# A change to a kernel

A Trainium2 kernel in raw Bass. Each change is traced through the code before it is run; then its result is given, and at the end why.

## The inputs

From the reference program:

~~~python
D_MODEL = 1024
BATCH = 1
SEQ = 256
DEPTH = 2
N_HEADS = 16
N_KV_HEADS = 4
HEAD_DIM = D_MODEL // N_HEADS
KV_GROUP = N_HEADS // N_KV_HEADS
QKV_DIM = (N_HEADS + 2 * N_KV_HEADS) * HEAD_DIM
SCALE = HEAD_DIM ** -0.5
GRID_W = 64
ROPE_THETA = 10000.0
ROPE_AXIS_DIM = HEAD_DIM // 2
Q_BLOCK = 128
WINDOW = 128
N_MIXERS = 2
N_REL_BUCKETS = 32
REL_MAX_DIST = 128
N_GROUPS = 4
EXPERTS_PER_GROUP = 4
N_EXPERTS = N_GROUPS * EXPERTS_PER_GROUP
TOP_K_IN_GROUP = 2
D_EXPERT = D_MODEL // 2
NORM_EPS = 1e-6
NEG_INF = -1e30
kernel_name = 'hybrid_axial_window_gqa_hier_moe_encoder'
_drawn_inputs = setup_inputs
def setup_inputs(seed: int = 0) -> dict:
    key = jax.random.key(seed)
    ks = jax.random.split(key, 16)
    f32 = jnp.float32
    nrm = lambda k, shape, scale: jax.random.normal(k, shape, f32) * scale
    return {
        'x': nrm(ks[0], (BATCH, SEQ, D_MODEL), 1.0),
        'ln_mix': 1.0 + nrm(ks[1], (DEPTH, D_MODEL), 0.02),
        'w_qkv': nrm(ks[2], (DEPTH, D_MODEL, QKV_DIM), D_MODEL ** -0.5),
        'q_norm': 1.0 + nrm(ks[3], (DEPTH, HEAD_DIM), 0.02),
        'k_norm': 1.0 + nrm(ks[4], (DEPTH, HEAD_DIM), 0.02),
        'w_o': nrm(ks[5], (DEPTH, N_HEADS * HEAD_DIM, D_MODEL), (N_HEADS * HEAD_DIM) ** -0.5),
        'rel_bias': nrm(ks[6], (N_HEADS, N_REL_BUCKETS), 0.5),
        'sinks': nrm(ks[7], (DEPTH // N_MIXERS, N_HEADS), 0.5),
        'ln_ffn': 1.0 + nrm(ks[8], (DEPTH, D_MODEL), 0.02),
        'w_group': nrm(ks[9], (DEPTH, D_MODEL, N_GROUPS), D_MODEL ** -0.5),
        'w_expert': nrm(ks[10], (DEPTH, D_MODEL, N_EXPERTS), D_MODEL ** -0.5),
        'w1': nrm(ks[11], (DEPTH, N_EXPERTS, D_MODEL, D_EXPERT), D_MODEL ** -0.5),
        'w3': nrm(ks[12], (DEPTH, N_EXPERTS, D_MODEL, D_EXPERT), D_MODEL ** -0.5),
        'w2': nrm(ks[13], (DEPTH, N_EXPERTS, D_EXPERT, D_MODEL), D_EXPERT ** -0.5),
    }
def setup_inputs(seed=0):
    import zlib
    import numpy as np
    out = dict(_drawn_inputs(seed))
    spreads = {}
    factors = {'ln_mix': 8.0, 'q_norm': 3.485, 'k_norm': 8.0, 'sinks': 8.0}
    for name, (base, spread) in spreads.items():
        noise = np.random.default_rng([zlib.crc32(name.encode()), seed]).standard_normal(out[name].shape)
        drawn = base * np.exp(spread * noise) if base else spread * noise
        out[name] = __import__('jax').numpy.asarray(drawn.astype(out[name].dtype))
    for name, factor in factors.items():
        out[name] = (out[name] * factor).astype(out[name].dtype)
    return out
~~~

## The kernel

This version passes the check below. Parts that the changes do not touch are left out, as marked.

~~~python
from contextlib import ExitStack
import concourse.bass as bass
import numpy as np
from concourse import mybir
F32 = mybir.dt.float32
I32 = mybir.dt.int32
ALU = mybir.AluOpType
ACT = mybir.ActivationFunctionType
AX = mybir.AxisListType.X
P = 128
D = 1024
SEQ = 256
TT = SEQ // P
KB = D // P
DEPTH = 2
HEADS, KV_HEADS, HD = 16, 4, 64
NQ, NKV = HEADS * HD, KV_HEADS * HD
SCALE = HD ** -0.5
EPS = 1e-6
NEG = -1e30
WINDOW = 128
BUCKETS = 32
GROUPS, PER_GROUP = 4, 4
# ... lines 24 to 27 left out
SLOTS = 32
ROUNDS = P // SLOTS
QUARTERS = 4
UNIT = 4096
LOGITS = GROUPS + EXPERTS
REL = 2 * SEQ
STEPS = 2 * TT
SLICES = 2 * STEPS
DUOS = 2 * SLICES
def shape_constants():
    i = np.arange(P)
    ident = np.eye(P, dtype=np.float32)
    before = (i[:, None] < i[None, :]).astype(np.float32)
    slot = np.broadcast_to(np.arange(SLOTS, dtype=np.float32), (P, SLOTS))
    place_no = slot + np.float32(1.0)
    group = np.broadcast_to(np.arange(EXPERTS, dtype=np.float32) // PER_GROUP, (P, EXPERTS))
    half = HD // 4
# ... lines 45 to 52 left out
    nb = BUCKETS // 2
# ... lines 54 to 61 left out
def encoder(nc, x, ln_mix, w_qkv, q_norm, k_norm, w_o, rel_bias, sinks, ln_ffn, w_group, w_expert,
            w1, w3, w2, table, spread, out):
    with ExitStack() as ctx:
        def sb(name, shape, dt=F32):
            return ctx.enter_context(nc.sbuf_tensor(name, shape, dt))
        def sem(name):
            return ctx.enter_context(nc.semaphore(name))
        x_sb = sb("x_sb", [P, TT, D])
        ring = sb("ring", [P, 6, UNIT])
        attw = sb("attw", [P, 5, UNIT])
        work = sb("work", [P, UNIT])
        TABLE = table.shape[1]
        consts = sb("consts", [P, TABLE])
        ones = sb("ones", [P, P])
        ropet = sb("ropet", [P, 2, 2, TT, HD])
        wr = sb("wr", [P, KB, LOGITS])
# ... lines 78 to 84 stand in the diff
        ps = ctx.enter_context(nc.psum_tensor("ps", [P, 8, 512], F32))
        bias_dram = nc.dram_tensor("bias_rows", (HEADS, REL), F32, kind="Internal").ap()
        o = 0
        ident, o = consts[:, o:o + P], o + P
        flip, o = consts[:, o:o + P], o + P
        before, o = consts[:, o:o + P], o + P
# ... lines 91 to 103 left out
        wo = attw[:, 3:5, :].rearrange("p u f -> p (u f)").rearrange("p (b f) -> p b f", b=KB)
        def odd_w13(which, kh):
            return w13_view(attw[:, 2 * which + kh, :])
        def odd_w2(kh):
            return ring_w2(1) if kh else w2_view(attw[:, 4, :])
        vv = attw[:, 0, 0:512].rearrange("p (t c) -> p t c", t=TT)
# ... lines 110 to 124 stand in the diff
        rel_rows = work[0:HEADS, 128:128 + BUCKETS]
        rel_t = posm[0:BUCKETS + 1, 0, :]
        xg = work[:, 0:2048].rearrange("p (k c) -> p k c", k=KB)
# ... lines 128 to 130 left out
        ropet_flat = ropet.rearrange("p w c t d -> p (w c t d)")
        pg = ropet_flat[:, 0:256].rearrange("p (t e s) -> p t e s", t=TT, e=PER_GROUP)
        pc = ropet_flat[:, 256:384].rearrange("p (t e s) -> p t e s", t=TT, e=2)
# ... lines 134 to 143 stand in the diff
        wkv_landed = [sem(f"wkv_landed{kh}") for kh in range(2)]
        wq_landed = [sem(f"wq_landed{a}") for a in range(2)]
        wo_landed = sem("wo_landed")
        even_landed = [sem(f"even_landed{u}") for u in range(5)]
        odd_landed = [sem(f"odd_landed{u}") for u in range(5)]
        last_landed = sem("last_landed")
        bias_written, out_written = sem("bias_written"), sem("out_written")
# ... lines 151 to 159 stand in the diff
        wo_done, attn_added = sem("wo_done"), sem("attn_added")
        logits_done, exp_in, exp_out, sel_ready = sem("logits_done"), sem("exp_in"), sem("exp_out"), sem("sel_ready")
# ... lines 162 to 185 left out
        extra = [MoeSems(f"x{L}_", 1) for L in range(DEPTH)]
        extra_landed = [sem(f"extra_landed{L}") for L in range(DEPTH)]
        SMALL = 16 * 5
        first_banks = (6, 7, 5, 4)
# ... lines 190 to 195 stand in the diff
        block = ctx.enter_context(nc.Block())
        @block.sync
        def _(sp):
            def load_wqkv(L, u):
                c = (NQ, 0, 512)[u]
                src = w_qkv[L].rearrange("(k p) f -> p k f", p=P)[:, :, c:c + 512]
                if u == 0:
                    for kh in range(2):
                        sp.dma_start(wqkv[u][:, 4 * kh:4 * kh + 4, :], src[:, 4 * kh:4 * kh + 4, :]).then_inc(wkv_landed[kh], 16)
                else:
                    sp.dma_start(wqkv[u], src).then_inc(wq_landed[u - 1], 16)
# ... lines 207 to 210 left out
            def load_unit(L, pair, u, landed, dst=None):
                view = (w1v, w3v, w2v)[u // 2]
                if dst is None:
                    dst = ring_w2(u % 2) if u >= 4 else ring_w13(u // 2, u % 2)
                for e in range(2):
                    sp.dma_start(dst[:, e], view[L, pair, u % 2, e]).then_inc(landed, 16)
# ... lines 217 to 240 left out
            sp.dma_start(x_sb[:, 0, :], xv[:, 0, :]).then_inc(x_landed[0], 16)
            sp.dma_start(gain_rows[0:DEPTH * KB, :], ln_mix.rearrange("l (k p) -> (l k) p", p=P)).then_inc(turn_landed, 16)
            sp.dma_start(rel_rows, rel_bias).then_inc(turn_landed, 16)
            sp.dma_start(x_sb[:, 1, :], xv[:, 1, :]).then_inc(x_landed[1], 16)
            load_wqkv(0, 0)
            load_wqkv(0, 1)
            sp.wait_ge(bias_copied, 1)
            sp.dma_start(bias_dram, bias_rows).then_inc(bias_written, 16)
# ... lines 249 to 252 left out
            load_unit(0, 0, 5, last_landed)
            for L in range(DEPTH):
# ... lines 255 to 260 stand in the diff
                load_odd(L, 1, (3, 4))
                for i in range(PAIRS - 1):
                    load_over(L, i)
                if L + 1 < DEPTH:
                    sp.wait_ge(main.w13_used, 4 * n - 3)
                    load_wqkv(L + 1, 0)
                    sp.wait_ge(main.w13_used, 4 * n - 2)
                    load_wqkv(L + 1, 1)
                    sp.wait_ge(main.w13_used, 4 * n - 1)
                    load_wqkv(L + 1, 2)
                    sp.wait_ge(main.w13_used, 4 * n)
                    sp.wait_ge(main.w2_used, 3 * n - 2)
                    for a in range(2):
                        load_wo(L + 1, a)
                with sp.If(more_rounds(sp, L) > 0):
                    with sp.Fori(0, ROUNDS - 1) as r:
                        with sp.Fori(0, PAIRS) as i:
                            sp.wait_ge(extra[L].w2_used, r * (3 * PAIRS) + 3 * i + 1)
                            for u in range(6):
                                load_unit(L, i, u, extra_landed[L])
                    sp.wait_ge(extra[L].scattered, (ROUNDS - 1) * PAIRS)
                if L + 1 < DEPTH:
# ... lines 283 to 290 stand in the diff
                else:
                    sp.wait_ge(moe_out_act, 2 * DEPTH)
                sp.dma_start(out.rearrange("b (t p) d -> p (b t) d", p=P)[:, tt, :],
                             x_sb[:, tt, :]).then_inc(out_written, 16)
            sp.wait_ge(out_written, 16 * TT)
        @block.gpsimd
        def _(pool):
# ... lines 298 to 300 left out
            for L in range(DEPTH):
                for w, g in enumerate((q_norm, k_norm)):
                    pool.dma_start(gqk[:, L, w, :], g[L:L + 1, :].broadcast_to([P, HD])).then_inc(small_landed, 16)
            pool.dma_start(sink[:, :], sinks.broadcast_to([P, HEADS])).then_inc(small_landed, 16)
            load_router(0)
# ... lines 306 to 318 stand in the diff
                tile = bass.AP(tensor=bias_dram.tensor, offset=start, ap=[[1, P], [REL, 2], [1, SEQ]])
                pool.dma_start(bias_sb[b], tile).then_inc(bias_landed[b], 16)
        @block.scalar
        def _(act):
# ... lines 323 to 326 left out
            def square_x(n):
                for tt in range(TT):
                    if n == 0:
                        act.wait_ge(x_landed[tt], 16)
                    elif n % 2:
                        act.wait_ge(attn_added, 4 * (n // 2) + 2 * tt + 2)
# ... lines 333 to 335 left out
                    if tt:
                        act.wait_ge(squared, TT * n + tt)
# ... lines 338 to 397 stand in the diff
                act.wait_ge(rstd_ready, 2 * L + 2)
                for tt in range(TT):
                    act.wait_ge(seeded, TT * L + tt + 1)
                    act.activation(x_sb[:, tt, :], x_sb[:, tt, :], ACT.Copy, scale=rstd[:, tt:tt + 1]).then_inc(x_scaled, 1)
                for n in range(2):
                    act.wait_ge(exp_in, 2 * L + n + 1)
                    if n == 0:
                        act.activation(rt[8][:, 0:TT * GROUPS], rt[8][:, 0:TT * GROUPS], ACT.Exp).then_inc(exp_out, 1)
                    else:
                        act.activation(rt[9][:, 0:TT], rt[9][:, 0:TT], ACT.Exp).then_inc(exp_out, 1)
# ... lines 408 to 432 left out
        def _(dve):
            steps = [0]
            def step(ins):
                steps[0] += 1
                ins.then_inc(dve_step, 1)
                dve.wait_ge(dve_step, steps[0])
# ... lines 439 to 441 left out
            dve.tensor_copy(gains.rearrange("p n k -> p (n k)"), ps[:, 0, 0:2 * DEPTH * KB]).then_inc(gains_ready, 1)
            dve.tensor_copy(rel_t[0:BUCKETS, :], ps[0:BUCKETS, 0, 64:64 + HEADS]).then_inc(gains_ready, 1)
            dve.wait_ge(gains_ready, 2)
            def make_rotary_tables():
                dve.wait_ge(small_landed, SMALL)
                dve.wait_ge(table_landed, 16)
                for w in range(2):
                    g = gqk[:, 0, w, :].rearrange("p (a f s) -> p a f s", a=2, f=2)
                    for tt in range(TT):
                        for f in range(2):
                            dve.tensor_tensor(ropet[:, w, 0, tt, :].rearrange("p (a f s) -> p a f s", a=2, f=2)[:, :, f, :],
                                              g[:, :, f, :], rope_raw[:, 0, tt], ALU.mult)
                            ins = dve.scalar_tensor_tensor(
# ... lines 455 to 467 stand in the diff
                    for kh in range(2):
                        dve.wait_ge(xt_done, 4 * n + 2 * tt + kh + 1)
                        g = gains[:, n // 2 + DEPTH * (n % 2), 4 * kh:4 * kh + 4].unsqueeze(2).broadcast_to([P, 4, P])
                        dve.tensor_tensor(xT[:, 4 * kh:4 * kh + 4, P * tt:P * tt + P],
                                          ps[:, 4 + 2 * tt + kh, :].rearrange("p (k q) -> p k q", k=4), g,
                                          ALU.mult).then_inc(xt_copied, 1)
            def head_norm(L, g):
# ... lines 475 to 530 stand in the diff
                for h in range(2):
                    ins = dve.tensor_tensor_reduce(prob[:, b, h, :], bank[:, h, :], bias_sb[b][:, h, :], SCALE,
                                                   sink[:, h0 + h:h0 + h + 1], ALU.add, ALU.max, mx[:, u % 2, h:h + 1])
                step(ins)
                step(dve.tensor_tensor(sd[:, u % 2, :], sink[:, h0:h0 + 2], mx[:, u % 2, :], ALU.subtract))
                dve.tensor_scalar(nb[:, u % 2, :], mx[:, u % 2, :], -1.0, None, ALU.mult).then_inc(max_ready, 1)
            def duo_scale(L, u):
                dve.wait_ge(exp_done, DUOS * L + u + 1)
                total = sm[:, u % 2, :]
                if L == 1:
                    step(dve.tensor_tensor(rs[:, u % 2, :], total, se[:, u % 2, :], ALU.add))
                    total = rs[:, u % 2, :]
                step(dve.reciprocal(rc[:, u % 2, :], total))
                for h in range(2):
                    ins = dve.tensor_scalar(prob[:, u % 4, h, :], prob[:, u % 4, h, :], rc[:, u % 2, h:h + 1], None, ALU.mult)
# ... lines 546 to 555 stand in the diff
                                              by_tile(5, 8))
            oh1, sel, eg, e12 = by_tile(6, E), by_tile(7, E), by_tile(8, GROUPS), rt[9][:, 0:TT]
# ... lines 558 to 560 left out
            def choose(L):
# ... lines 562 to 566 left out
                for vals, top, at in ((lg8, top_g, at_g), (lm, top_e, at_e)):
                    for tt in range(TT):
                        ins = dve.max(top[:, tt, :], vals[:, tt, :])
                    step(ins)
                    for tt in range(TT):
                        ins = dve.max_index(at[:, tt, :], top[:, tt, :], vals[:, tt, :])
                    step(ins)
                    if vals is lg8:
                        for tt in range(TT):
                            ins = dve.tensor_scalar(off[:, tt, :], group_no, at[:, tt, 0:1], NEG, ALU.not_equal, ALU.mult)
                        step(ins)
                        step(dve.tensor_tensor(lm, le, off, ALU.add))
                for tt in range(TT):
                    ins = dve.tensor_scalar(oh1[:, tt, :], slot_no[:, 0:E], at_e[:, tt, 0:1], None, ALU.is_equal)
                step(ins)
                for tt in range(TT):
                    ins = dve.scalar_tensor_tensor(sel[:, tt, :], slot_no[:, 0:E], at_e[:, tt, 1:2], oh1[:, tt, :],
# ... lines 584 to 627 left out
            def moe_pair(L, m, R, i, group, j, first=False, last=False):
# ... lines 629 to 645 left out
                for tt in range(TT):
                    for e in range(2):
                        to, of = SLOTS * (2 * tt + e), SLOTS * (2 * e + tt)
                        ins = dve.tensor_copy(y_sb[to:to + SLOTS, 0:512], ps[of:of + SLOTS, 4, :])
# ... lines 650 to 661 left out
            for L in range(DEPTH):
                copy_xt(2 * L, 0)
                mean_square(2 * L)
                copy_xt(2 * L, 1)
                inverse_rms(2 * L)
# ... lines 667 to 687 stand in the diff
                copy_xt(2 * L + 1, 1)
                inverse_rms(2 * L + 1)
# ... lines 690 to 695 left out
                with dve.If(more_rounds(dve, L) > 0):
                    m = extra[L]
                    dve.wait_ge(main.scattered, PAIRS * (L + 1))
                    with dve.Fori(0, ROUNDS - 1) as r:
                        dve.tensor_scalar(posm[:, :, :], posm[:, :, :], -float(SLOTS), None, ALU.add).then_inc(m.pg_built, 1)
# ... lines 701 to 709 left out
        def _(pe):
            def turn_x(n, only=None):
                for tt in range(TT) if only is None else [only]:
                    if n == 0:
                        pe.wait_ge(x_landed[tt], 16)
                    elif n % 2:
                        pe.wait_ge(attn_added, 4 * (n // 2) + 2 * tt + 2)
                    elif tt == 0:
                        pe.wait_ge(moe_out_dve, n)
                    else:
                        pe.wait_ge(moe_out_act, n)
                    for kh in range(2):
                        for k in range(4):
                            c = (4 * kh + k) * P
                            last = pe.transpose(ps[:, 4 + 2 * tt + kh, P * k:P * k + P], x_sb[:, tt, c:c + P], ident)
                        last.then_inc(xt_done, 1)
# ... lines 726 to 729 left out
            pe.transpose(ps[0:BUCKETS, 0, 64:64 + HEADS], rel_rows, ident[0:HEADS, 0:HEADS]).then_inc(gains_turned, 1)
            branched = []
            for L in range(DEPTH):
                order = ident if L == 0 else flip
                turn_x(2 * L)
                if L == 0:
                    pe.wait_ge(gains_ready, 2)
# ... lines 737 to 785 stand in the diff
                                             qT[HD * c:HD * c + HD, a, tt, 2 * jj + h, :],
                                             kT[HD * c:HD * c + HD, a, :], start=True, stop=True,
                                             tile_position=(HD * c, 0))
                            if h:
# ... lines 790 to 844 stand in the diff
                        last = pe.matmul(ps[:, 2 * tt + half, :], ident, x_sb[:, tt, 512 * half:512 * half + 512], start=True, stop=True)
# ... lines 846 to 848 left out
                for tt in range(TT):
                    pe.wait_ge(xt_copied, 8 * L + 6 + 2 * tt)
# ... lines 851 to 857 left out
                E = EXPERTS
# ... lines 859 to 861 left out
                def gather(m, q, bank):
                    room = ps[:, bank, :].rearrange("p (k e t s) -> p k e t s", k=2, e=PER_GROUP, t=TT)
# ... lines 864 to 992 left out
~~~

## The check

Each version is built for the chip and then run in the instruction-level simulator with its race detector on. The run must end, and the outputs must be finite and agree with the reference within bounds. A version can fail by a data race, a semaphore race, a deadlock, NaN or inf, wrong values, a read of memory that it has not written, or a refusal by the build. The simulator fills memory that was never written with NaN and refuses most reads of bytes that still belong to an earlier tile. The race detector takes semaphore waits and drains, with what follows from them, as order. Queue order serves between TensorE's matmuls and transposes, except in the row-tile case below; on another engine it does not order a compute instruction's write after an earlier compute instruction's read, whatever the distance. It also counts as data races, when nothing orders them, two engines on one PSUM bank and 32-partition quadrant, reads included; two matmuls from different row tiles of one tiling mode into one bank and quadrant; and two Pool instructions in which different Q7 cores both read or both write the same 16 partitions, the cores being counted from each operand's start partition. A wait on an engine's compute instruction covers its earlier compute instructions. Most reads of SBUF or PSUM bytes last written under another tensor's name are refused, padding included.

## Change 1, to the kernel above

~~~diff
--- before.py
+++ after.py
@@ -78,7 +78,7 @@
         gqk = sb("gqk", [P, DEPTH, 2, HD])
         gains = sb("gains", [P, 2 * DEPTH, KB])
         sink = sb("sink", [P, HEADS])
-        stat = sb("stat", [P, 71])
+        stat = sb("stat", [P, 95])
         posm = sb("posm", [P, TT, EXPERTS])
         comb = sb("comb", [P, TT, EXPERTS])
         flag = sb("flag", [P, DEPTH], I32)
@@ -110,15 +110,14 @@
         kT = attw[:, 0, 512:1024].rearrange("p (a t) -> p a t", a=2)
         qn = attw[:, 0, 1024:2048].rearrange("p (b c) -> p b c", b=2)
         kn = attw[:, 0, 2048:2560].rearrange("p (t c) -> p t c", t=TT)
-        pT = [attw[:, 0, o:o + 1024].rearrange("p (c t q) -> p c t q", c=2, t=TT) for o in (2048, 1024)]
+        pT = [attw[:, 0, o:o + 1024].rearrange("p (c t q) -> p c t q", c=2, t=TT) for o in (2048, 3072)]
         qT = attw[:, 1, 0:2048].rearrange("p (a t j q) -> p a t j q", a=2, t=TT, j=4)
         prob = attw[:, 1, 2048:4096].rearrange("p (b h k) -> p b h k", b=4, h=2)
         xT = work[:, 0:2048].rearrange("p (k t) -> p k t", k=KB)
         oT = work[:, 0:2048].rearrange("p (b t) -> p b t", b=KB)
         t0, t1, t2, sq = (work[:, 2048 + 512 * n:2560 + 512 * n] for n in range(4))
         square_dump = work[:, 2048:3072]
-        bias_sb = [room.rearrange("p (h k) -> p h k", h=2) for room in
-                   (attw[:, 0, 3072:3584], attw[:, 0, 3584:4096], ropet.rearrange("p w c t d -> p (w c t d)"), t2)]
+        bias_sb = [ring[:, 5, 512 * b:512 * b + 512].rearrange("p (h k) -> p h k", h=2) for b in range(4)]
         bias_rows = work[0:HEADS, 3072:3584]
         spread_sb = work[0:BUCKETS + 1, 3584:4096]
         gain_rows = work[0:2 * DEPTH * KB, 0:128]
@@ -134,10 +133,11 @@
         pcT = ropet_flat[:, 384:512]
         rt = [work[:, 2048 + 64 * n:2112 + 64 * n] for n in range(14)]
         top_at = work[:, 3840:3840 + 8 * 2 * TT].bitcast(mybir.dt.uint32)
-        ssq, ms, root, rstd = stat[:, 0:2], stat[:, 2:4], stat[:, 4:6], stat[:, 6:8]
+        ssq, ms, rstd = stat[:, 0:2], stat[:, 2:4], stat[:, 6:8]
         ms_r2 = stat[:, 8:10]
-        hs, hm, hr, hrq = (stat[:, 10 + 8 * n:18 + 8 * n] for n in range(4))
-        mx, nb, sm, sd, se, rc, rs = (stat[:, 42 + 4 * n:46 + 4 * n].rearrange("p (b h) -> p b h", b=2) for n in range(7))
+        hs, hm, hr = (stat[:, 10 + 8 * n:18 + 8 * n] for n in range(3))
+        q_scale = stat[:, 63:95].rearrange("p (t h) -> p t h", t=TT)
+        mx, nb, sm, sd, se, rc, rs = (stat[:, 34 + 4 * n:38 + 4 * n].rearrange("p (b h) -> p b h", b=2) for n in range(7))
         x_landed = [sem(f"x_landed{tt}") for tt in range(TT)]
         table_landed, small_landed = sem("table_landed"), sem("small_landed")
         turn_landed, spread_landed, wr_landed = sem("turn_landed"), sem("spread_landed"), sem("wr_landed")
@@ -151,9 +151,10 @@
         bias_landed = [sem(f"bias_landed{b}") for b in range(4)]
         consts_set, gains_turned, gains_ready = sem("consts_set"), sem("gains_turned"), sem("gains_ready")
         bias_made, bias_copied, rope_ready = sem("bias_made"), sem("bias_copied"), sem("rope_ready")
-        squared, ms_ready, root_ready, rstd_ready = sem("squared"), sem("ms_ready"), sem("root_ready"), sem("rstd_ready")
+        squared, ms_ready, ms_log, rstd_ready = sem("squared"), sem("ms_ready"), sem("ms_log"), sem("rstd_ready")
         xt_done, xt_copied = sem("xt_done"), sem("xt_copied")
-        qkv_done, sq_done, hms_ready, hroot_ready = sem("qkv_done"), sem("sq_done"), sem("hms_ready"), sem("hroot_ready")
+        qkv_done, sq_done, hms_ready, hms_log, hroot_ready = (sem("qkv_done"), sem("sq_done"), sem("hms_ready"), sem("hms_log"),
+                                                              sem("hroot_ready"))
         qkn_ready, turned, turn_copied = sem("qkn_ready"), sem("turned"), sem("turn_copied")
         scored, max_ready, exp_done, p_ready = sem("scored"), sem("max_ready"), sem("exp_done"), sem("p_ready")
         pt_done, pt_copied, pv_done, o_copied = sem("pt_done"), sem("pt_copied"), sem("pv_done"), sem("o_copied")
@@ -190,6 +191,10 @@
         w1v = w1.rearrange("l (q e) (h k p) f -> l q h e p k f", e=2, h=2, p=P)
         w3v = w3.rearrange("l (q e) (h k p) f -> l q h e p k f", e=2, h=2, p=P)
         w2v = w2.rearrange("l (q e) (h k p) f -> l q h e p k f", e=2, h=2, p=P)
+        def duo_place(u):
+            step, b = divmod(u, 4)
+            a, tt = divmod(step, 2)
+            return tt, 8 * a + 4 * (b % 2) + 2 * (b // 2)
         def more_rounds(eng, L):
             eng.wait_ge(flag_ready, L + 1)
             return eng.value_load(flag[0:1, L:L + 1], min_val=0, max_val=1)
@@ -255,6 +260,9 @@
                 n = PAIRS * (L + 1)
                 sp.wait_ge(qkv_done, 6 * (L + 1))
                 load_odd(L, 1, (2,))
+                if L:
+                    sp.wait_ge(max_ready, DUOS * (L + 1))
+                    load_unit(L, 0, 5, last_landed)
                 sp.wait_ge(pv_done, SLICES * (L + 1))
                 load_odd(L, 1, (0, 1))
                 sp.wait_ge(wo_done, 4 * (L + 1))
@@ -283,8 +291,6 @@
                     load_even(L + 1, 0, range(3))
                     sp.wait_ge(bias_landed[3], 16)
                     load_even(L + 1, 0, range(3, 5))
-                    sp.wait_ge(bias_landed[3], 16 * STEPS)
-                    load_unit(L + 1, 0, 5, last_landed)
             for tt in range(TT):
                 if tt == 0:
                     sp.wait_ge(moe_out_dve, 2 * DEPTH)
@@ -306,13 +312,10 @@
             pool.wait_ge(logits_done, 1)
             load_router(1)
             pool.wait_ge(bias_written, 16)
-            pool.wait_ge(qkv_done, 6 * (DEPTH - 1) + 2)
-            pool.wait_ge(qkn_ready, 6 * (DEPTH - 1))
+            pool.wait_ge(qkv_done, 6 * (DEPTH - 1) + 1)
             for u in range(DUOS):
-                s, b = divmod(u, 4)
-                tt, a = divmod(s, 2)
-                c, jj = b % 2, b // 2
-                h = 8 * a + 4 * c + 2 * jj
+                b = u % 4
+                tt, h = duo_place(u)
                 if u >= 4:
                     pool.wait_ge(max_ready, DUOS + u - 3)
                 start = h * REL + P - P * tt
@@ -338,60 +341,81 @@
                     act.activation(square_dump, x_sb[:, tt, :], ACT.Square,
                                    accum_out=ssq[:, tt:tt + 1]).then_inc(squared, 1)
                 act.wait_ge(ms_ready, n + 1)
-                act.activation(root, ms, ACT.Sqrt).then_inc(root_ready, 1)
+                act.activation(ms, ms, ACT.Ln).then_inc(ms_log, 1)
+                act.wait_ge(ms_log, n + 1)
+                act.activation(rstd, ms, ACT.Exp, scale=-0.5).then_inc(rstd_ready, 1)
             for L in range(DEPTH):
+                act.preload_act_table_set("natural_log_exp_and_others")
                 square_x(2 * L)
                 if L == 0:
                     act.wait_ge(bias_made, 1)
                     act.copy(bias_rows, ps[0:HEADS, 3, 0:REL]).then_inc(bias_copied, 1)
-                for g in range(6):
-                    nh = KV_HEADS if g < 2 else 8
+                def square_heads(g):
+                    w = KV_HEADS * HD if g < 2 else 512
                     act.wait_ge(qkv_done, 6 * L + g + 1)
-                    if g == 0:
-                        act.wait_ge(rstd_ready, 2 * L + 1)
-                    if L == 0 and g == 0:
-                        act.wait_ge(bias_written, 16)
                     if 6 * L + g:
                         act.wait_ge(hms_ready, 6 * L + g)
-                    act.activation(sq[:, 0:nh * HD], ps[:, g, 0:nh * HD], ACT.Square).then_inc(sq_done, 1)
+                    act.activation(sq[:, 0:w], ps[:, g, 0:w], ACT.Square).then_inc(sq_done, 1)
+                def inverse_head_rms(g):
+                    nh = KV_HEADS if g < 2 else 8
                     act.wait_ge(hms_ready, 6 * L + g + 1)
-                    act.activation(hr[:, 0:nh], hm[:, 0:nh], ACT.Sqrt).then_inc(hroot_ready, 1)
-                    if g == 3:
-                        act.wait_ge(turned, 5 * L + 1)
-                        act.copy(kT.rearrange("p a t -> p (a t)"), ps[:, 6, :]).then_inc(turn_copied, 1)
-                    if g == 4:
-                        act.wait_ge(turned, 5 * L + 2)
-                        act.copy(qT[:, 0, 0].rearrange("p j q -> p (j q)"), ps[:, 7, :]).then_inc(turn_copied, 1)
-                act.wait_ge(consts_set, 1)
-                act.activation(stat[:, 70:71], ones[:, 0:1], ACT.Exp)
+                    act.activation(hm[:, 0:nh], hm[:, 0:nh], ACT.Ln).then_inc(hms_log, 1)
+                    act.wait_ge(hms_log, 6 * L + g + 1)
+                    act.activation(hr[:, 0:nh], hm[:, 0:nh], ACT.Exp, scale=-0.5).then_inc(hroot_ready, 1)
+                def copy_k():
+                    act.wait_ge(turned, 5 * L + 1)
+                    act.copy(kT.rearrange("p a t -> p (a t)"), ps[:, 6, :]).then_inc(turn_copied, 1)
                 def copy_q(n):
                     a, tt = divmod(n, 2)
                     act.wait_ge(turned, 5 * L + 2 + n)
-                    act.copy(qT[:, a, tt].rearrange("p j q -> p (j q)"), ps[:, 7 - n % 2, :]).then_inc(turn_copied, 1)
-                copy_q(1)
-                copy_q(2)
+                    act.copy(qT[:, a, tt].rearrange("p j q -> p (j q)"),
+                             ps[:, (7, 6, 4, 5)[n], :]).then_inc(turn_copied, 1)
+                def exps(u):
+                    act.wait_ge(max_ready, DUOS * L + u + 1)
+                    if u >= 4:
+                        act.wait_ge(pt_done, DUOS * L + u - 3)
+                    tt, h0 = duo_place(u)
+                    for h in range(2):
+                        src, scale = ((ps[:, u % 4, 256 * h:256 * h + 256], q_scale[:, tt, h0 + h:h0 + h + 1]) if L == 0 else
+                                      (prob[:, u % 4, h, :], 1.0))
+                        last = act.activation(prob[:, u % 4, h, :], src, ACT.Exp, bias=nb[:, u % 2, h:h + 1],
+                                              scale=scale, accum_out=sm[:, u % 2, h:h + 1])
+                    if L == 1:
+                        last = act.activation(se[:, u % 2, :], sd[:, u % 2, :], ACT.Exp)
+                    last.then_inc(exp_done, 1)
                 def copy_probs(u):
                     v, c = divmod(u, 2)
                     act.wait_ge(pt_done, DUOS * L + u + 1)
                     if v >= 2:
                         act.wait_ge(pv_done, SLICES * L + v - 1)
                     act.copy(pT[v % 2][:, c],
-                             ps[:, 4 + u % 2, :].rearrange("p (t q) -> p t q", t=TT)).then_inc(pt_copied, 1)
-                for u in range(DUOS):
-                    act.wait_ge(max_ready, DUOS * L + u + 1)
-                    if u >= 4:
-                        act.wait_ge(pt_done, DUOS * L + u - 3)
-                    for h in range(2):
-                        src, scale = (ps[:, u % 4, 256 * h:256 * h + 256], SCALE) if L == 0 else (prob[:, u % 4, h, :], 1.0)
-                        last = act.activation(prob[:, u % 4, h, :], src, ACT.Exp, bias=nb[:, u % 2, h:h + 1],
-                                              scale=scale, accum_out=sm[:, u % 2, h:h + 1])
-                    if L == 1:
-                        last = act.activation(se[:, u % 2, :], sd[:, u % 2, :], ACT.Exp)
-                    last.then_inc(exp_done, 1)
-                    if u == 0:
+                             ps[:, 6, :].rearrange("p (t q) -> p t q", t=TT)).then_inc(pt_copied, 1)
+                for g in range(4):
+                    if L == 0 and g == 0:
+                        act.wait_ge(bias_written, 16)
+                    square_heads(g)
+                    if g == 3:
+                        copy_k()
+                    inverse_head_rms(g)
+                copy_q(0)
+                exps(0)
+                copy_q(1)
+                exps(1)
+                square_heads(4)
+                exps(2)
+                copy_probs(0)
+                inverse_head_rms(4)
+                for u in range(3, DUOS):
+                    exps(u)
+                    if u == 7:
+                        square_heads(5)
+                    copy_probs(u - 2)
+                    if u == 5:
+                        copy_q(2)
+                    if u == 7:
+                        inverse_head_rms(5)
+                    if u == 9:
                         copy_q(3)
-                    if u >= 2:
-                        copy_probs(u - 2)
                 copy_probs(DUOS - 2)
                 copy_probs(DUOS - 1)
                 square_x(2 * L + 1)
@@ -455,13 +479,11 @@
                                 ropet[:, w, 1, tt, :].rearrange("p (a f s) -> p a f s", a=2, f=2)[:, :, f, :],
                                 g[:, :, 1 - f, :], -1.0 if f == 0 else 1.0, rope_raw[:, 1, tt], ALU.mult, ALU.mult)
                 ins.then_inc(rope_ready, 1)
-                dve.wait_ge(rope_ready, 1)
+                step(dve.tensor_tensor(gqk[:, 1, 1, :], gqk[:, 1, 1, :], gqk[:, 1, 0, :], ALU.mult))
             def mean_square(n):
                 dve.wait_ge(squared, TT * (n + 1))
                 dve.tensor_scalar(ms, ssq, 1.0 / D, EPS, ALU.mult, ALU.add).then_inc(ms_ready, 1)
             def inverse_rms(n):
-                dve.wait_ge(root_ready, n + 1)
-                dve.reciprocal(rstd, root).then_inc(rstd_ready, 1)
                 dve.wait_ge(rstd_ready, n + 1)
             def copy_xt(n, only=None):
                 for tt in range(TT) if only is None else [only]:
@@ -475,56 +497,68 @@
                 tt, part = g % 2, g // 2
                 nh = KV_HEADS if part == 0 else 8
                 w = nh * HD
+                heads = lambda ap: ap[:, 0:w].rearrange("p (h d) -> p h d", h=nh)
+                by_j = lambda ap: ap[:, 0:w].rearrange("p (c j d) -> p c j d", j=4, c=2)
+                shaped = by_j if part else heads
+                raw = ps[:, g, :]
+                if part == 0:
+                    dst = kn[:, tt, :].rearrange("p (h d) -> p h d", h=nh)
+                else:
+                    slot = 2 * (part - 1) + tt
+                    dst = qn[:, slot % 2, :].rearrange("p (j c d) -> p c j d", j=4, c=2)
+                def rotate(src):
+                    which = 0 if part else 1
+                    C, S = ropet[:, which, 0, tt, :], ropet[:, which, 1, tt, :]
+                    dve.tensor_tensor(heads(t1), heads(src), C.unsqueeze(1).broadcast_to([P, nh, HD]), ALU.mult)
+                    split = lambda ap: ap[:, 0:w].rearrange("p (h a f s) -> p h a f s", h=nh, a=2, f=2)
+                    Sf = S.rearrange("p (a f s) -> p a f s", a=2, f=2)
+                    for f in range(2):
+                        for a in range(2):
+                            ins = dve.tensor_tensor(split(t2)[:, :, a, f, :], split(src)[:, :, a, 1 - f, :],
+                                                    Sf[:, a, f, :].unsqueeze(1).broadcast_to([P, nh, HD // 4]), ALU.mult)
+                    step(ins)
+                    if part and slot >= 2:
+                        dve.wait_ge(turned, 5 * L + slot)
+                    dve.tensor_tensor(dst, shaped(t1), shaped(t2), ALU.add).then_inc(qkn_ready, 1)
+                if part and L == 0:
+                    dve.wait_ge(qkv_done, 6 * L + g + 1)
+                    dve.wait_ge(qkn_ready, 6 * L + g)
+                    rotate(raw)
                 dve.wait_ge(sq_done, 6 * L + g + 1)
                 step(dve.tensor_reduce(hs[:, 0:nh], sq[:, 0:w].rearrange("p (h d) -> p h d", h=nh), AX, ALU.add))
                 dve.tensor_scalar(hm[:, 0:nh], hs[:, 0:nh], ms_r2[:, tt:tt + 1], EPS, ALU.mult, ALU.add).then_inc(hms_ready, 1)
                 dve.wait_ge(hroot_ready, 6 * L + g + 1)
-                step(dve.reciprocal(hrq[:, 0:nh], hr[:, 0:nh]))
-                step(dve.tensor_scalar(hs[:, 0:nh], hrq[:, 0:nh], rstd[:, tt:tt + 1], None, ALU.mult))
-                heads = lambda ap: ap[:, 0:w].rearrange("p (h d) -> p h d", h=nh)
-                step(dve.tensor_tensor(heads(t0), heads(ps[:, g, :]), hs[:, 0:nh].unsqueeze(2).broadcast_to([P, nh, HD]), ALU.mult))
-                if g == 5:
-                    duo_max(L, 0)
-                if part == 0:
-                    dve.wait_ge(qkv_done, 6 * L + 2)
-                    dve.tensor_scalar(vv[:, tt, :], ps[:, g, 256:512], rstd[:, tt:tt + 1], None, ALU.mult)
-                    dst = kn[:, tt, :].rearrange("p (h d) -> p h d", h=nh)
-                    shaped = lambda ap: ap[:, 0:w].rearrange("p (h d) -> p h d", h=nh)
-                else:
-                    slot = 2 * (part - 1) + tt
+                if part and L == 0:
+                    step(dve.tensor_scalar(q_scale[:, tt, 8 * part - 8:8 * part], hr, rstd[:, tt:tt + 1], SCALE, ALU.mult, ALU.mult))
+                    return
+                step(dve.tensor_scalar(hs[:, 0:nh], hr[:, 0:nh], rstd[:, tt:tt + 1], None, ALU.mult))
+                if part:
                     if slot >= 2:
                         dve.wait_ge(turned, 5 * L + slot)
-                    dst = qn[:, slot % 2, :].rearrange("p (j c d) -> p c j d", j=4, c=2)
-                    shaped = lambda ap: ap[:, 0:w].rearrange("p (c j d) -> p c j d", j=4, c=2)
-                which = 0 if part else 1
+                    for c in range(2):
+                        ins = dve.tensor_tensor(dst[:, c], by_j(raw)[:, c],
+                                                hs[:, 4 * c:4 * c + 4].unsqueeze(2).broadcast_to([P, 4, HD]), ALU.mult)
+                    ins.then_inc(qkn_ready, 1)
+                    return
+                step(dve.tensor_tensor(heads(t0), heads(raw), hs[:, 0:nh].unsqueeze(2).broadcast_to([P, nh, HD]), ALU.mult))
+                dve.wait_ge(qkv_done, 6 * L + 2)
+                dve.tensor_scalar(vv[:, tt, :], ps[:, g, 256:512], rstd[:, tt:tt + 1], None, ALU.mult)
                 if L == 0:
-                    C, S = ropet[:, which, 0, tt, :], ropet[:, which, 1, tt, :]
-                    step(dve.tensor_tensor(heads(t1), heads(t0), C.unsqueeze(1).broadcast_to([P, nh, HD]), ALU.mult))
-                    split = lambda ap: ap[:, 0:w].rearrange("p (h a f s) -> p h a f s", h=nh, a=2, f=2)
-                    Sf = S.rearrange("p (a f s) -> p a f s", a=2, f=2)
-                    for f in range(2):
-                        for a in range(2):
-                            ins = dve.tensor_tensor(split(t2)[:, :, a, f, :], split(t0)[:, :, a, 1 - f, :],
-                                                    Sf[:, a, f, :].unsqueeze(1).broadcast_to([P, nh, HD // 4]), ALU.mult)
-                    step(ins)
-                    dve.tensor_tensor(dst, shaped(t1), shaped(t2), ALU.add).then_inc(qkn_ready, 1)
+                    rotate(t0)
                 else:
-                    gain = gqk[:, L, which, :]
-                    if part:
-                        for c in range(2):
-                            ins = dve.tensor_tensor(dst[:, c], shaped(t0)[:, c], gain.unsqueeze(1).broadcast_to([P, 4, HD]), ALU.mult)
-                    else:
-                        ins = dve.tensor_tensor(dst, shaped(t0), gain.unsqueeze(1).broadcast_to([P, nh, HD]), ALU.mult)
-                    ins.then_inc(qkn_ready, 1)
+                    dve.tensor_tensor(dst, heads(t0), gqk[:, L, 1, :].unsqueeze(1).broadcast_to([P, nh, HD]),
+                                      ALU.mult).then_inc(qkn_ready, 1)
             def duo_max(L, u):
                 bank = ps[:, u % 4, :].rearrange("p (h k) -> p h k", h=2)
                 dve.wait_ge(scored, DUOS * L + u + 1)
                 if L == 0:
                     step(dve.tensor_reduce(mx[:, u % 2, :], bank, AX, ALU.max))
-                    dve.tensor_scalar(nb[:, u % 2, :], mx[:, u % 2, :], -SCALE, None, ALU.mult).then_inc(max_ready, 1)
+                    tt, h0 = duo_place(u)
+                    dve.scalar_tensor_tensor(nb[:, u % 2, :], mx[:, u % 2, :], -1.0, q_scale[:, tt, h0:h0 + 2],
+                                             ALU.mult, ALU.mult).then_inc(max_ready, 1)
                     return
                 s, b = divmod(u, 4)
-                h0 = 8 * (s % 2) + 4 * (b % 2) + 2 * (b // 2)
+                tt, h0 = duo_place(u)
                 dve.wait_ge(bias_landed[b], 16 * (s + 1))
                 if u >= 4:
                     dve.wait_ge(pt_done, DUOS * L + u - 3)
@@ -546,10 +580,12 @@
                 ins.then_inc(p_ready, 1)
                 dve.wait_ge(p_ready, DUOS * L + u + 1)
             def copy_o(L, s):
-                tt, a = divmod(s, 2)
+                a, tt = divmod(s, 2)
                 dve.wait_ge(pv_done, SLICES * L + 2 * s + 2)
+                if s == 0:
+                    dve.wait_ge(qkv_done, 6 * (L + 1))
                 dve.tensor_copy(oT[:, 4 * a:4 * a + 4, P * tt:P * tt + P],
-                                ps[:, 6 + s % 2, :].rearrange("p (j q) -> p j q", j=4)).then_inc(o_copied, 1)
+                                ps[:, 7, :].rearrange("p (j q) -> p j q", j=4)).then_inc(o_copied, 1)
             E = EXPERTS
             by_tile = lambda n, w: rt[n][:, 0:TT * w].rearrange("p (t w) -> p t w", t=TT)
             lg8, top_g, le, off, lm, top_e = (by_tile(0, 8), by_tile(1, 8), by_tile(2, E), by_tile(3, E), by_tile(4, E),
@@ -667,21 +703,26 @@
                 step(dve.scalar_tensor_tensor(ms_r2, rstd, 1.0 / HD, rstd, ALU.mult, ALU.mult))
                 if L == 0:
                     make_rotary_tables()
-                for g in range(6):
+                for g in range(4):
                     head_norm(L, g)
+                duo_max(L, 0)
                 for u in range(1, DUOS):
                     duo_max(L, u)
                     duo_scale(L, u - 1)
-                    if u >= 8 and u % 4 == 0:
-                        copy_o(L, u // 4 - 2)
+                    if u == 2:
+                        head_norm(L, 4)
+                    if u == 6:
+                        head_norm(L, 5)
+                    if u % 4 == 3 and u >= 7:
+                        copy_o(L, u // 4 - 1)
                 duo_scale(L, DUOS - 1)
-                copy_o(L, STEPS - 2)
-                copy_o(L, STEPS - 1)
                 for n in range(4):
                     tt, half = divmod(n, 2)
                     dve.wait_ge(wo_done, 4 * L + n + 1)
                     xs = x_sb[:, tt, 512 * half:512 * half + 512]
-                    dve.tensor_tensor(xs, xs, ps[:, n, :], ALU.add).then_inc(attn_added, 1)
+                    dve.tensor_tensor(xs, xs, ps[:, (4, 5, 2, 3)[n], :], ALU.add).then_inc(attn_added, 1)
+                    if n == 1:
+                        copy_o(L, STEPS - 1)
                     if n == 3:
                         copy_xt(2 * L + 1, 0)
                 mean_square(2 * L + 1)
@@ -737,49 +778,45 @@
                     pe.wait_ge(consts_set, 1)
                     pe.wait_ge(spread_landed, 16)
                     pe.matmul(ps[0:HEADS, 3, 0:REL], rel_t, spread_sb, start=True, stop=True).then_inc(bias_made, 1)
-                for g in range(6):
+                def qkv(g, ks=range(KB)):
                     part, tt = divmod(g, 2)
-                    pe.wait_ge(xt_copied, 8 * L + 2 * tt + 2)
-                    if g in (4, 5):
-                        pe.wait_ge(xt_copied, 8 * L + 4)
-                    if L == 0 and g == 3:
-                        pe.wait_ge(bias_copied, 1)
-                    if part:
-                        pe.wait_ge(wq_landed[part - 1], 16 * (L + 1))
-                    for k in range(KB):
+                    if ks[0] == 0:
+                        pe.wait_ge(xt_copied, 8 * L + 2 * tt + 2)
+                        if L == 0 and g == 3:
+                            pe.wait_ge(bias_copied, 1)
+                        if part:
+                            pe.wait_ge(wq_landed[part - 1], 16 * (L + 1))
+                    for k in ks:
                         if part == 0 and k % 4 == 0:
                             pe.wait_ge(wkv_landed[k // 4], 16 * (L + 1))
                         last = pe.matmul(ps[:, g, :], xT[:, k, P * tt:P * tt + P], wqkv[part][:, k, :],
                                          start=(k == 0), stop=(k == KB - 1))
-                    last.then_inc(qkv_done, 1)
-                    if g == 3:
-                        pe.wait_ge(xt_copied, 8 * L + 4)
-                        pe.wait_ge(qkn_ready, 6 * L + 2)
-                        for a in range(2):
-                            for t in range(TT):
-                                last = pe.transpose(ps[:, 6, 256 * a + P * t:256 * a + P * t + P],
-                                                    kn[:, t, P * a:P * a + P], ident)
-                        last.then_inc(turned, 1)
-                    if g == 4:
-                        pe.wait_ge(qkn_ready, 6 * L + 3)
-                        for j in range(4):
-                            last = pe.transpose(ps[:, 7, P * j:P * j + P], qn[:, 0, P * j:P * j + P], order)
-                        last.then_inc(turned, 1)
+                    if ks[-1] == KB - 1:
+                        last.then_inc(qkv_done, 1)
+                def turn_k():
+                    pe.wait_ge(qkn_ready, 6 * L + 2)
+                    pe.wait_ge(xt_copied, 8 * L + 4)
+                    for a in range(2):
+                        for t in range(TT):
+                            last = pe.transpose(ps[:, 6, 256 * a + P * t:256 * a + P * t + P],
+                                                kn[:, t, P * a:P * a + P], ident)
+                    last.then_inc(turned, 1)
                 def turn_q(n):
                     pe.wait_ge(qkn_ready, 6 * L + 3 + n)
-                    pe.wait_ge(turn_copied, 5 * L + n)
+                    if n == 1:
+                        pe.wait_ge(turn_copied, 5 * L + 1)
                     for j in range(4):
-                        last = pe.transpose(ps[:, 7 - n % 2, P * j:P * j + P], qn[:, n % 2, P * j:P * j + P], order)
+                        last = pe.transpose(ps[:, (7, 6, 4, 5)[n], P * j:P * j + P], qn[:, n % 2, P * j:P * j + P], order)
                     last.then_inc(turned, 1)
                 def scores(v):
-                    tt, a, jj = v // 4, v // 2 % 2, v % 2
+                    step, jj = divmod(v, 2)
+                    a, tt = divmod(step, 2)
                     if v < 2:
-                        pe.wait_ge(turn_copied, 5 * L + 2)
                         pe.wait_ge(qkn_ready, 6 * L + 2 + 2 * v)
                     else:
                         pe.wait_ge(exp_done if L == 0 else max_ready, DUOS * L + 2 * v - 2)
-                    if v == 2:
-                        pe.wait_ge(turn_copied, 5 * L + 5)
+                    if jj == 0:
+                        pe.wait_ge(turn_copied, 5 * L + 2 + step)
                     for h in range(2):
                         for c in range(2):
                             last = pe.matmul(ps[:, 2 * jj + c, 256 * h:256 * h + 256],
@@ -790,55 +827,93 @@
                                 last.then_inc(scored, 1)
                 def turn_probs(u):
                     pe.wait_ge(p_ready, DUOS * L + u + 1)
-                    if u >= 2:
-                        pe.wait_ge(pt_copied, DUOS * L + u - 1)
+                    if u:
+                        pe.wait_ge(pt_copied, DUOS * L + u)
+                    else:
+                        pe.wait_ge(turn_copied, 5 * L + 3)
                     for t in range(TT):
                         for h in range(2):
                             q0 = 256 * t + P * h
-                            last = pe.transpose(ps[:, 4 + u % 2, q0:q0 + P], prob[:, u % 4, h, P * t:P * t + P], order)
+                            last = pe.transpose(ps[:, 6, q0:q0 + P], prob[:, u % 4, h, P * t:P * t + P], order)
                     last.then_inc(pt_done, 1)
                 def weigh(v):
                     s, jj = divmod(v, 2)
-                    a = s % 2
+                    a = s // 2
                     pe.wait_ge(pt_copied, DUOS * L + 2 * v + 2)
-                    if s >= 2:
-                        pe.wait_ge(o_copied, STEPS * L + s - 1)
+                    if s and not jj:
+                        pe.wait_ge(o_copied, STEPS * L + s)
                     for t in range(TT):
                         for c in range(2):
                             kv = HD * (2 * a + c)
-                            last = pe.matmul(ps[HD * c:HD * c + HD, 6 + s % 2, 256 * jj:256 * jj + 256],
+                            last = pe.matmul(ps[HD * c:HD * c + HD, 7, 256 * jj:256 * jj + 256],
                                              vv[:, t, kv:kv + HD], pT[v % 2][:, c, t, :],
                                              start=(t == 0), stop=(t == TT - 1), tile_position=(0, HD * c))
                     last.then_inc(pv_done, 1)
-                def project(n):
+                def project(n, bs):
                     tt, half = divmod(n, 2)
-                    for b in range(KB):
-                        last = pe.matmul(ps[:, n, :], oT[:, b, P * tt:P * tt + P], wo[:, b, 512 * half:512 * half + 512],
+                    if bs[0] == 0:
+                        pe.wait_ge(wo_landed, 64 * (L + 1))
+                        pe.wait_ge(o_copied, STEPS * L + tt + 1)
+                        if tt == 0:
+                            pe.wait_ge(turn_copied, 5 * L + 5)
+                        else:
+                            pe.wait_ge(exp_done if L == 0 else max_ready, DUOS * (L + 1))
+                    if bs[0] <= 4 <= bs[-1]:
+                        pe.wait_ge(o_copied, STEPS * L + tt + 3)
+                    for b in bs:
+                        last = pe.matmul(ps[:, (4, 5, 2, 3)[n], :], oT[:, b, P * tt:P * tt + P], wo[:, b, 512 * half:512 * half + 512],
                                          start=(b == 0), stop=(b == KB - 1))
-                    last.then_inc(wo_done, 1)
+                    if bs[-1] == KB - 1:
+                        last.then_inc(wo_done, 1)
+                for g in range(3):
+                    qkv(g)
+                turn_k()
+                qkv(3)
+                turn_q(0)
+                qkv(4, range(0, 2))
+                scores(0)
+                qkv(4, range(2, 4))
                 turn_q(1)
-                scores(0)
-                turn_q(2)
+                qkv(4, range(4, 6))
                 scores(1)
-                turn_q(3)
+                qkv(4, range(6, 8))
                 for v in range(SLICES):
                     turn_probs(2 * v)
+                    if v == 0:
+                        qkv(5, range(0, 2))
+                    if v == 1:
+                        qkv(5, range(2, 4))
+                    if v == 2:
+                        qkv(5, range(6, 8))
+                    if v == 4:
+                        project(0, range(0, 2))
+                    if v == 5:
+                        project(0, range(2, 4))
+                    if v == 6:
+                        project(1, range(0, 2))
+                    if v == 7:
+                        project(0, range(4, 6))
                     turn_probs(2 * v + 1)
+                    if v:
+                        weigh(v - 1)
+                    if v == 1:
+                        turn_q(2)
+                    if v == 3:
+                        turn_q(3)
                     if v + 2 < SLICES:
                         scores(v + 2)
-                    if v:
-                        weigh(v - 1)
-                pe.wait_ge(wo_landed, 64 * (L + 1))
-                pe.wait_ge(exp_done if L == 0 else max_ready, DUOS * (L + 1))
-                pe.wait_ge(o_copied, STEPS * L + 2)
-                project(0)
+                    if v == 1:
+                        qkv(5, range(4, 6))
+                    if v == 6:
+                        project(1, range(2, 4))
+                    if v == 7:
+                        project(0, range(6, 8))
+                project(1, range(4, 8))
                 weigh(SLICES - 1)
-                project(1)
-                pe.wait_ge(o_copied, STEPS * (L + 1))
-                for n in range(2, 4):
-                    project(n)
-                    if n == 2:
-                        turn_x(2 * L + 1, 0)
+                project(2, range(0, 4))
+                project(2, range(4, 8))
+                turn_x(2 * L + 1, 0)
+                project(3, range(0, 8))
                 turn_x(2 * L + 1, 1)
                 def seed(tt):
                     for half in range(2):
~~~

### Trace

1. Hunks in order.
 - `stat` grows to 95 columns.
 - `pT[1]` moves to `attw[:, 0, 3072:4096]`. All four `bias_sb` tiles move to `ring[:, 5, 0:2048]`.
 - `root` and `hrq` go, `q_scale` comes at columns 63 to 94, and `mx`..`rs` start at 34.
 - Semaphores `ms_log` and `hms_log` come, and `root_ready` goes.
 - `duo_place` gives the step order (a, tt).
 - Sync: the last unit of layer 1 now waits for `max_ready`. Pool: the bias loads wait for `qkv_done` 7.
 - Scalar: Ln and Exp replace Sqrt. Squares, turns, exps and probability copies are interleaved.
 - Vector: raw rotation in layer 0, gains folded in layer 1, and `head_norm` 4 and 5 placed inside the duo loop. `copy_o` reads bank 7.
 - Tensor: `qkv` and `project` are split, the banks of `turn_q` are (7,6,4,5), `turn_probs` uses bank 6 and `weigh` bank 7.

2. Space in `stat`. `hs, hm, hr` take 10 to 33, the seven small arrays take 34 to 61, and `q_scale` takes 63 to 94 (2 x 16 = 32). Nothing overlaps, and 95 columns hold it.

3. Arithmetic of layer 0. Scores use unscaled rotated q, and `q_scale` = `hr * rstd * SCALE` is positive, so the maximum may be taken first. `nb` = -mx * q_scale and the Exp takes `scale=q_scale[...]`, a [P,1] operand, which ScalarE accepts. Part 1 writes heads 0 to 7 and part 2 heads 8 to 15. `duo_place(8)` gives a = 1, tt = 0, head 8, which part 2 must have filled. In layer 1 the product of both gains sits in `gqk[:, 1, 1, :]`, which leaves the dot product equal.

4. Does Ln in place on `ms` race with its next writer? `mean_square(n+1)` follows `dve.wait_ge(rstd_ready, n + 1)`, and that increment comes after both activations. For `rstd`, the read by the x scaling precedes `squared`, then `ms_ready`, before the next Exp writes it. Ordered.

5. Bank 3, layer 0: `rotate(raw)` increments `qkn_ready` before Scalar may have squared bank 3. `scores(1)` writes banks 2 and 3 after `qkn_ready` 4 only. But `scores(0)`, earlier on the same queue, waits for `turn_copied` 2, which is `copy_q(0)`. Scalar issues that after `square_heads(3)`, so its completion covers the square.

6. `bias_sb` in ring unit 5. The DMA starts after `qkv_done` 7, which the PE reaches after all its layer 0 matmuls. The unit is reloaded after `max_ready` 32, which covers the last bias read. Both ends are held by waits.

7. `oT` over `xT`: `copy_o(L, 0)` waits for `qkv_done` 6(L+1), and later copies follow it. `qkv(5)` finishes at PE v = 2, ahead of that copy.

8. Waits by hand, layer 0, first trips.
 - PE: `qkv` 0 to 3, `turn_q(0)`, `scores(0)`, `turn_q(1)`, `scores(1)`, and `qkv(4)` complete, so `qkv_done` = 5 and `scored` = 4.
 - Vector: `duo_max(0)`, then u = 1 runs `duo_max(1)` and `duo_scale(0)`. u = 2 runs `duo_max(2)` (`max_ready` = 3), `duo_scale(1)` and `head_norm(4)`, which waits for `sq_done` 5.
 - Scalar: `exps(0)`, `exps(1)` and then `square_heads(4)`, which needs `max_ready` 2, `qkv_done` 5 and `hms_ready` 4. `sq_done` reaches 5. `exps(2)` needs `max_ready` 3, already given. `copy_probs(0)` needs `pt_done` 1, which `turn_probs(0)` gives. Then `inverse_head_rms(4)` lets Vector go on.

9. Middle trips. Vector u = 3, 4, 5 give `max_ready` 4, 5, 6. Scalar runs `exps(3)`, `copy_probs(1)`, and so on, with `copy_q(2)` at u = 5. PE v = 1 does `turn_q(2)` after `qkn_ready` 5, then `scores(3)` and `qkv(5, range(4, 6))`. v = 2 runs `turn_probs(4)` and completes `qkv(5)`, so `qkv_done` = 6. All of these can be met.

10. Vector u = 6. `duo_max(6)` makes `max_ready` 7 and `duo_scale(5)` waits for `exp_done` 6. Then `head_norm(L, 5)` runs. Its raw rotation can proceed: `qkv_done` 6, `qkn_ready` 5, and `turned` 3 are reached. Then comes `dve.wait_ge(sq_done, 6 * L + g + 1)`, that is `sq_done` 6. Who gives the sixth? Only `square_heads(5)`.

11. Scalar reaches it in `for u in range(3, DUOS)`: `exps(u)` first, then `if u == 7: square_heads(5)`. `exps(7)` begins with `act.wait_ge(max_ready, DUOS * L + u + 1)`, that is 8. The eighth increment is `duo_max(7)`, at Vector u = 7, after `head_norm(5)` on the same stream. At that point `max_ready` = 7 and `sq_done` = 5. `max_ready` is incremented only in the two branches of `duo_max`, once per duo. So Vector waits for Scalar's square, and Scalar waits for Vector's next maximum.

12. Could the square come sooner? Scalar at u = 6 does `exps(6)` and `copy_probs(4)` only, with no call for head group 5. PE cannot help: neither semaphore is its own. The cycle depends on no data and no timing, and it closes in layer 0. For group 4 there was no cycle, because `square_heads(4)` and `inverse_head_rms(4)` both stand before `exps(3)`.

13. Another place, layer 1: in `head_norm(1, 2)` the multiplies read `hs` and increment `qkn_ready`, then return. `head_norm(1, 3)` waits for `sq_done` 10 and writes `hs` with `tensor_reduce`. Does `sq_done` 10 cover that read? Scalar's square waits for `hms_ready` 9, given before the multiplies, and for `qkv_done` 10, whose PE stream has waited only for `qkn_ready` 8 by then. Nothing orders the write after the read, so this is a write-after-read race. It lies in layer 1, beyond the hang.

14. Weighing: the cycle of steps 10 and 11 is certain on every schedule and is met in layer 0. The `hs` race sits in layer 1 and would not be reached. The forecast is a hang, with Vector waiting for `sq_done` 6 and Scalar for `max_ready` 8.

Verdict before the run: it deadlocks (chance of passing: 2 in 100).

### Result

The version failed with a data race.

~~~text
PsumBankConflict: PSUM bank conflict (core 0): DVE READ(ps) and the earlier Activation READ(ps) both use PSUM bank 2, partitions 0-31, and nothing orders them: the earlier instruction is Activation instruction #15 and engine DVE is only synchronized with Activation instructions through #14.
Prior Instruction I-567 : ACT Activation wait:S[hms_ready]>=2 out=[dt.float32@work_set+3584:[[4096, 128], [1, 512]]] in=[dt.float32@ps_set+1024:[[4096, 128], [1, 512]], 0, 1, 0] func=ActivationFunctionType.Square  update:S[sq_done]++1
Current Instruction I-1178 : DVE TensorTensor wait:S[qkn_ready]>=2 out=[dt.float32@work_set+2560:[[4096, 128], [1, 512]]] in=[dt.float32@ps_set+1024:[[4096, 128], [1, 512]], dt.float32@ropet_set:[[512, 128], [0, 8], [1, 64]]] op=AluOpType.mult 
Prior Instruction Traceback:
  File 
~~~

## Trying a fix

The message names two readers of PSUM bank 2: ScalarE's Square of `ps_set+1024`, which increments `sq_done`, and VectorE's TensorTensor from that bank into `work_set+2560`, which is `t1`. The latter is the first product of `rotate(raw)` in `head_norm(0, 2)`. The change put it before the `sq_done` wait; both engines start from `qkv_done` 3, so nothing orders the reads. The traceback is cut. The repair must order every raw rotation and its square, one after the other; placing the rotation after `hms_ready` does so for groups 2 to 5 and still lets ScalarE compute Ln and Exp beside it. Behind this stand the cycle of steps 10 and 11, which needs both halves of group 5 before `exps(7)`, and the `hs` race of step 13, which needs a `qkn_ready` wait before the reduction.

~~~diff
--- before.py
+++ after.py
@@ -408,10 +408,10 @@
                 for u in range(3, DUOS):
                     exps(u)
-                    if u == 7:
+                    if u == 6:
                         square_heads(5)
                     copy_probs(u - 2)
                     if u == 5:
                         copy_q(2)
-                    if u == 7:
+                    if u == 6:
                         inverse_head_rms(5)
                     if u == 9:
@@ -521,11 +521,10 @@
                         dve.wait_ge(turned, 5 * L + slot)
                     dve.tensor_tensor(dst, shaped(t1), shaped(t2), ALU.add).then_inc(qkn_ready, 1)
-                if part and L == 0:
-                    dve.wait_ge(qkv_done, 6 * L + g + 1)
-                    dve.wait_ge(qkn_ready, 6 * L + g)
-                    rotate(raw)
+                dve.wait_ge(qkn_ready, 6 * L + g)
                 dve.wait_ge(sq_done, 6 * L + g + 1)
                 step(dve.tensor_reduce(hs[:, 0:nh], sq[:, 0:w].rearrange("p (h d) -> p h d", h=nh), AX, ALU.add))
                 dve.tensor_scalar(hm[:, 0:nh], hs[:, 0:nh], ms_r2[:, tt:tt + 1], EPS, ALU.mult, ALU.add).then_inc(hms_ready, 1)
+                if part and L == 0:
+                    rotate(raw)
                 dve.wait_ge(hroot_ready, 6 * L + g + 1)
                 if part and L == 0:
~~~

`sq_done` now precedes each raw read. At u = 6 ScalarE needs `max_ready` 7, `qkv_done` 6 and `pt_done` 5. VectorE gives the maxima before `head_norm(L, 5)`, and TensorE completes group 5 after `turn_probs(4)`, so both halves of group 5 finish before `exps(7)` and the cycle opens. The `qkn_ready` wait is on an increment already issued and cannot block. The remaining risk is a hidden fault at left-out lines, such as the seed banks; passing is likely. Chance of passing: 82 in 100.

The patched version passed the check.

The run confirms the whole patch in the simulator; it was not run on a chip, and no hunk was tested alone. It cures the fault and gives up the overlap of raw rotation with its own group's square. The first try says the cycle "needs both halves of group 5 before `exps(7)`" and the race "needs a `qkn_ready` wait": `head_norm(L, 5)` placed after `duo_max(7)`, and a second `hs` array, would also serve.

## Why change 1 failed

The rule is in the check's text and in the Trainium skill's page "PSUM — Partial Sum Buffer": two engines on one bank and quadrant conflict, reads included. The page measured ScalarE-read with VectorE-read raising `PSUM_COLLISION` on trn2, mostly with wrong read data. A chip is exposed whenever the two reads overlap. The kernel before the change read the bank after `hroot_ready`, which follows that group's Square.

The trace in hindsight. Step 5 is where the race was within reach. It notes that `rotate(raw)` may run "before Scalar may have squared bank 3", then asks only about the later write by `scores(1)`, not whether two reads need an order. Step 8 starts from groups 0 to 3 finished and so passes over them. Step 14 then forecasts a hang, and the verdict a deadlock; the run ended earlier, at the race in group 2 of layer 0.

The cycle of steps 10 to 12 holds on recount, and the race came before it. The failing version never showed it as a message. The patched version calls `square_heads(5)` and `inverse_head_rms(5)` at `u == 6`, so `exps(7)` no longer stands ahead of them.

The unordered rewrite of `hs` in step 13 also recounts and was not reported either. In the patched version, `dve.wait_ge(qkn_ready, 6 * L + g)` ahead of the reduction makes group 3 of layer 1 wait for `qkn_ready` 9, the increment of group 2's last multiply, which covers both reads of `hs`.

To carry over. When a change moves a PSUM read ahead of the wait on another engine's read of the same bank, check that some remaining wait still orders the two; two reads by ScalarE and VectorE in one bank and quadrant already conflict.
